# A change to a kernel

A Trainium2 kernel in Tile for eight cores. Each change is traced through the code before it is run; then its result is given, and at the end why.

## The inputs

From the reference program:

~~~python
D_MODEL = 1024
BATCH = 1
SEQ = 1024
DEPTH = 1
HEAD_DIM = 64
HEADS_PER_GROUP = 8
DILATED_GROUPS = ((128, 1), (512, 4), (2048, 16))
N_ATTN_HEADS = HEADS_PER_GROUP * len(DILATED_GROUPS)
ATTN_QKV_WIDTH = N_ATTN_HEADS * HEAD_DIM
ATTN_OUT_WIDTH = HEADS_PER_GROUP * HEAD_DIM
N_FOURIER_GROUPS = 4
FOURIER_GROUP_DIM = 128
FOURIER_WIDTH = N_FOURIER_GROUPS * FOURIER_GROUP_DIM
D_FF = 4 * D_MODEL
NUM_BUCKETS = 32
REL_MAX_DISTANCE = 1024
Q_OFF = 0
K_OFF = Q_OFF + ATTN_QKV_WIDTH
V_OFF = K_OFF + ATTN_QKV_WIDTH
F_OFF = V_OFF + ATTN_QKV_WIDTH
GA_OFF = F_OFF + FOURIER_WIDTH
GF_OFF = GA_OFF + D_MODEL
IN_WIDTH = GF_OFF + D_MODEL
DEEPNORM_ALPHA = (2 * DEPTH) ** 0.25
DEEPNORM_BETA = (8 * DEPTH) ** -0.25
LN_EPS = 1e-5
NEG_INF = -1e30
kernel_name = "hybrid_fourier_dilated_attn_encoder"
_drawn_inputs = setup_float32
def setup_float32(seed: int = 0) -> dict:
    key = jax.random.key(0)
    ks = jax.random.split(key, 16)
    f32 = jnp.float32
    nrm = lambda k, shape, scale: jax.random.normal(k, shape, f32) * scale
    return {
        "x": nrm(ks[0], (BATCH, SEQ, D_MODEL), 1.0),
        "rel_bias": nrm(ks[1], (NUM_BUCKETS, N_ATTN_HEADS), 0.1),
        "w_in": nrm(ks[2], (DEPTH, D_MODEL, IN_WIDTH), D_MODEL ** -0.5),
        "w_fourier_out": nrm(ks[3], (DEPTH, FOURIER_WIDTH, D_MODEL), DEEPNORM_BETA * FOURIER_WIDTH ** -0.5),
        "w_attn_out": nrm(ks[4], (DEPTH, ATTN_OUT_WIDTH, D_MODEL), DEEPNORM_BETA * ATTN_OUT_WIDTH ** -0.5),
        "w_out": nrm(ks[5], (DEPTH, D_MODEL, D_MODEL), DEEPNORM_BETA * D_MODEL ** -0.5),
        "ln1_g": 1.0 + nrm(ks[6], (DEPTH, D_MODEL), 0.02),
        "ln1_b": nrm(ks[7], (DEPTH, D_MODEL), 0.02),
        "w_up": nrm(ks[8], (DEPTH, D_MODEL, D_FF), D_MODEL ** -0.5),
        "b_up": nrm(ks[9], (DEPTH, D_FF), 0.02),
        "w_down": nrm(ks[10], (DEPTH, D_FF, D_MODEL), DEEPNORM_BETA * D_FF ** -0.5),
        "b_down": nrm(ks[11], (DEPTH, D_MODEL), 0.02),
        "ln2_g": 1.0 + nrm(ks[12], (DEPTH, D_MODEL), 0.02),
        "ln2_b": nrm(ks[13], (DEPTH, D_MODEL), 0.02),
    }
def setup_float32(seed=0):
    import zlib
    import numpy as np
    out = dict(_drawn_inputs(seed))
    spreads = {}
    factors = {'rel_bias': 8.0,
     'w_attn_out': 3.436,
     'ln1_b': 2.766,
     'b_up': 4.658,
     'b_down': 3.946,
     'ln2_g': 2.889,
     'ln2_b': 2.747}
    for name, (base, spread) in spreads.items():
        noise = np.random.default_rng([zlib.crc32(name.encode()), seed]).standard_normal(out[name].shape)
        drawn = base * np.exp(spread * noise) if base else spread * noise
        out[name] = __import__('jax').numpy.asarray(drawn.astype(out[name].dtype))
    for name, factor in factors.items():
        out[name] = (out[name] * factor).astype(out[name].dtype)
    return out
def setup_inputs():
    return {k: jnp.asarray(v).astype(jnp.bfloat16) for k, v in setup_float32(0).items()}
~~~

## The kernel

This version passes the check below.

~~~python
import math
import numpy as np
import ml_dtypes
import concourse.bass as bass
from concourse import mybir
from concourse.masks import make_identity
BF = mybir.dt.bfloat16
F32 = mybir.dt.float32
ACT = mybir.ActivationFunctionType
OP = mybir.AluOpType
GROUPS = [list(range(8))]
ALPHA = 2.0 ** 0.25
MIX = 0.5 / ALPHA
EPS = 1e-5
NEG = -1e30
W = 384
CORES = ("core_a", "core_b", "hbm")
def input_shard_spec():
    return {
        "x": (None, None, CORES),
        "w_fourier_out": (None, None, CORES),
        "w_attn_out": (None, None, CORES),
        "w_up": (None, None, CORES),
        "b_up": (None, CORES),
        "w_down": (None, CORES, None),
    }
def _buckets(rel):
    n = np.abs(rel)
    n_f = np.maximum(n, 1).astype(np.float32)
    large = 8 + (np.log(n_f / 8) / math.log(1024 / 8) * 8).astype(np.int32)
    large = np.minimum(large, 15)
    return (np.where(rel > 0, 16, 0) + np.where(n < 8, n, large)).astype(np.int32)
def _bias_onehot():
    oh = np.zeros((33, 6, W), np.float32)
    for g, d in enumerate((1, 4, 16)):
        for rev in range(2):
            i = np.arange(W)
            rel = (192 - i) if rev else (i - 192)
            if g < 2:
                b, ok = _buckets(rel * d), np.abs(rel) <= 64
            else:
                b, ok = _buckets(rel // 2 * d), (rel % 2 == 0) & (np.abs(rel) <= 126)
            oh[b[ok], 3 * rev + g, i[ok]] = 1.0
            oh[32, 3 * rev + g, i[~ok]] = NEG
    return oh.reshape(33, 6 * W).astype(ml_dtypes.bfloat16)
def _chan_dft():
    ch = np.arange(64)[:, None]
    t = np.zeros((8, 64, 128), np.float64)
    for c in range(8):
        j = 2 * np.arange(64)[None, :] + c % 2
        a = 2 * np.pi * ((ch * j) % 128) / 128
        t[c, :, 0:64] = np.cos(a) * MIX / math.sqrt(128)
        t[c, :, 64:128] = np.sin(a) * MIX / math.sqrt(128)
    return t.reshape(8 * 64, 128).astype(ml_dtypes.bfloat16)
def _fold_sign():
    s = np.ones((8, 128), np.float32)
    s[1::2] = -1.0
    return s.reshape(1024, 1)
def _seq_dft():
    s = np.arange(512)
    a = 2 * np.pi * ((s[:, None] * s[None, :]) % 1024) / 1024
    t = np.stack([np.cos(a) / 32, np.sin(a) / 32], 0)
    return t.reshape(1024, 512).astype(ml_dtypes.bfloat16)
def _f32_consts():
    c = np.zeros((128, 198), np.float32)
    signs = ((1, -1, 1, -1), (1, 1, -1, -1), (1, -1, -1, 1))
    for n, o, at in ((32, 0, lambda b, t: 32 * b + t), (16, 131, lambda b, t: 4 * t + b)):
        for b in range(4):
            for t in range(n):
                for b2 in range(4):
                    c[at(b, t), o + at(b2, t)] = 0.25
                for j in range(3):
                    c[at(b, t), o + 4 * n + j] = signs[j][b]
    return c
def _tail_onehot():
    c = np.zeros((128, 6, 64), np.float32)
    for k in range(4):
        for p in range(128):
            c[p, k, 4 * (p % 16) + k] = 1.0
        for s in range(2):
            for u in range(16):
                c[32 * k + 16 * s + u, 4 + s, 4 * u + k] = 1.0
    return c.reshape(128, 384).astype(ml_dtypes.bfloat16)
def _red_onehot():
    c = np.zeros((128, 2, 32), np.float32)
    for s in range(2):
        for p in range(128):
            c[p, s, 16 * s + p % 16] = 1.0
    return c.reshape(128, 64).astype(ml_dtypes.bfloat16)
def _alt():
    r = np.where(np.arange(512) % 2 == 0, 1.0, -1.0) / 32
    return r.reshape(1, 512).astype(ml_dtypes.bfloat16)
def _weave(a, b):
    n, m = len(a), len(b)
    j = 0
    for i, f in enumerate(a):
        f()
        while j < m and (j + 1) * n <= (i + 1) * m:
            b[j]()
            j += 1
    for f in b[j:]:
        f()
def kernel(tc, ins, outs):
    with tc.manual_schedule():
        _kernel(tc, ins, outs)
def _kernel(tc, ins, outs):
    nc = tc.nc
    out = outs[0]
    oh_d = nc.inline_tensor(_bias_onehot(), name="oh_d")
    cd_d = nc.inline_tensor(_chan_dft(), name="cd_d")
    sd_d = nc.inline_tensor(_seq_dft(), name="sd_d")
    fc_d = nc.inline_tensor(_f32_consts(), name="fc_d")
    ro_d = nc.inline_tensor(_red_onehot(), name="ro_d")
    to_d = nc.inline_tensor(_tail_onehot(), name="to_d")
    al_d = nc.inline_tensor(_alt(), name="al_d")
    fl_d = nc.inline_tensor(np.eye(128, dtype=np.float32)[::-1].astype(ml_dtypes.bfloat16), name="fl_d")
    sg_d = nc.inline_tensor(_fold_sign(), name="sg_d")
    with (
        tc.sbuf_pool(name="sb", bufs=1) as sb,
        tc.sbuf_pool(name="wk", bufs=2) as wk,
        tc.psum_pool(name="ps", bufs=1) as ps,
        tc.tile_pool(name="dr", bufs=1, space=bass.MemoryType.DRAM) as dr,
        nc.allow_non_contiguous_dma(reason="small strided loads"),
        nc.allow_low_precision(reason="bf16 max"),
    ):
        def mm_tile(dt=F32, n=512):
            return ps.tile([128, n], dt, name="mm", tag="mm", bufs=3)
        def s_tile():
            return ps.tile([128, 512], F32, name="s", tag="s", bufs=3)
        def acc_tile():
            return ps.tile([128, 512], F32, name="acc", tag="acc", bufs=1)
        def sm_tile(shape, dt=F32):
            return ps.tile(shape, dt, name="sm", tag="sm", bufs=1)
        wz = sb.tile([128, 512], BF, name="wz")
        nc.vector.memset(wz[:], 0.0)
        def warm(n, w):
            pw = s_tile()
            for i in range(n):
                nc.tensor.matmul(pw[:, 0:w], wz[:, 0:128], wz[:, 0:w], start=True, stop=True, skip_group_check=True)
        warm(5, 512)
        w_in = ins["w_in"][0].rearrange("(k p) c -> p k c", p=128)
        tab = sb.tile([33, 3], BF, name="tab")
        nc.vector.memset(tab[32:33], 1.0)
        xk = sb.tile([128, 8, 128], BF, name="xk")
        nc.sync.dma_start(out=xk[:], in_=ins["x"][0].rearrange("(p t) d -> p t d", t=8))
        pid = nc.sync.partition_id()
        oh = sb.tile([33, 6 * W], BF, name="oh", tag="early2")
        flip = sb.tile([128, 128], BF, name="flip")
        nc.scalar.dma_start(out=oh[:], in_=oh_d[:, :])
        nc.scalar.dma_start(out=flip[:], in_=fl_d[:, :])
        wq = sb.tile([128, 8, 3, 128], BF, name="wq", tag="wqh", bufs=2)
        wv = sb.tile([128, 8, 3, 64], BF, name="wv", tag="wqh", bufs=2)
        def load_qk(g, c):
            o = 1536 * c + 512 * g
            nc.sync.dma_start(out=wq[:, :, g, 64 * c:64 * c + 64], in_=w_in[:, :, o:o + 512][:, :, bass.ds(pid * 64, 64)])
        load_qk(0, 0)
        load_qk(0, 1)
        nc.sync.dma_start(
            out=tab[0:32],
            in_=ins["rel_bias"].rearrange("b (g h) -> b g h", h=8)[:, :, bass.ds(pid, 1)].rearrange("b g o -> b (g o)"),
        )
        load_qk(1, 0)
        ident = sb.tile([128, 128], BF, name="ident")
        make_identity(nc, ident[:])
        V = sb.tile([128, 3, 8, 128], BF, name="V")
        nc.vector.memset(V[:, :, :, 64:128], 1.0)
        Q = sb.tile([65, 3, 1024], BF, name="Q")
        K = sb.tile([65, 3, 1024], BF, name="K", tag="kk")
        xm = sb.tile([128, 1024], BF, name="xm")
        xT = sb.tile([128, 8, 1024], BF, name="xT", tag="xt")
        big = sb.tile([128, 8, 1024], BF, name="bigr", tag="big")
        mTs = [sb.tile([128, 2, 8, 32], BF, name=f"mTall{h}") for h in range(2)]
        hTs = [sb.tile([128, 2, 8, 256], BF, name=f"hT{h}") for h in range(2)]
        cm = tc.collective(replica_groups=GROUPS, shared_outs=[xT[:], big[:], mTs[0][:], mTs[1][:], hTs[0][:]], sems=13)
        cc = cm.__enter__()
        def send(i, dst, src, cc=cc, **kw):
            inc = cc.remote_dma_broadcast_einops(dst, src, remote_sem=cc.sems[i], **kw)
            cc.wait_inc(cc.sems[i], inc, acquire=[dst])
        ag = dict(repeat="R p f -> S p R f")
        a2a = dict(rearrange="R p S t -> S p R t")
        px = mm_tile(BF, 1024)
        for t in range(8):
            nc.tensor.transpose(px[:, t * 128:(t + 1) * 128], xk[:, t, :], ident[:])
        def evac_x(cp, a, b):
            cp(xm[:, a:b].rearrange("c (p t) -> c p t", t=8), px[:].rearrange("c (t p) -> c p t", t=8)[:, a // 8:b // 8, :])
        evac_x(nc.vector.tensor_copy, 0, 256)
        nc.vector.memset(wq[0:1, 0, 1, 64:65], 0.0)
        evac_x(nc.scalar.copy, 256, 512)
        evac_x(nc.vector.tensor_copy, 512, 1024)
        nc.vector.memset(wq[0:1, 0, 2, 0:1], 0.0)
        for i, (a, b) in enumerate(((0, 256), (256, 512), (512, 1024))):
            send(i, xT[:, :, a:b], xm[:, a:b], **ag)
        load_qk(1, 1)
        load_qk(2, 0)
        load_qk(2, 1)
        mhalf = sb.tile([128, 2], F32, name="mhalf")
        nc.gpsimd.memset(mhalf[:], -0.5)
        mvs = [sb.tile([128, 6], F32, name=f"mv{i}") for i in range(9)]
        for mv in mvs:
            nc.gpsimd.memset(mv[:, 5:6], math.sqrt(EPS))
        for mv in mvs[0:4]:
            nc.gpsimd.memset(mv[:, 5:6], math.sqrt(EPS) / ALPHA)
        mvh = [sb.tile([128, 2, 6], BF, name=f"mvh{i}") for i in range(7)]
        for i in range(7):
            root = math.sqrt(EPS) / (ALPHA if i < 4 else 1.0)
            high = float(ml_dtypes.bfloat16(root))
            nc.gpsimd.memset(mvh[i][:, 0, 5:6], high)
            nc.gpsimd.memset(mvh[i][:, 1, 5:6], root - high)
        wf = sb.tile([128, 8, 128], BF, name="wf")
        sg = sb.tile([128, 1], F32, name="sg")
        cd = sb.tile([128, 128], BF, name="cd")
        u_sb = sb.tile([128, 1024], BF, name="u_sb")
        vT = sb.tile([128, 1024], BF, name="vT")
        ue = sb.tile([128, 512], BF, name="ue", tag="ue")
        uo = sb.tile([128, 512], BF, name="uo")
        al = sb.tile([128, 512], BF, name="al")
        z1 = sb.tile([128, 64], BF, name="z1")
        mneg = sb.tile([128, 128], BF, name="mneg")
        wg = sb.tile([128, 8, 2, 128], BF, name="wg")
        sd = sb.tile([128, 2, 4, 512], BF, name="sd", tag="sdd")
        wy = sb.tile([128, 8, 128], BF, name="wy")
        wo = sb.tile([128, 8, 1024], BF, name="wo")
        xo = sb.tile([128, 2, 8, 64], BF, name="xo")
        wu = sb.tile([128, 8, 512], BF, name="wu")
        wd = sb.tile([128, 4, 1024], BF, name="wd")
        def own_order(t, g, n):
            if g == 0:
                return t[:, 512 * n:512 * n + 512]
            m = 64 if g == 2 else 128
            return t.rearrange("c (r p) -> c p r", p=2 * m)[:, m * n:m * n + m, :]
        def by_class(t, g):
            return t if g == 0 else t.rearrange("c (p r) -> c p r", r=8 if g == 2 else 4)
        def evac_qk(n, g, p):
            cp = nc.vector.tensor_copy if g == 1 and n == 0 else nc.scalar.copy
            cp(own_order(Q[0:64, g, :], g, n), by_class(p[0:64, :], g))
            cp(own_order(K[0:64, g, :], g, n), by_class(p[64:128, :], g))
        def proj_qk(n, g):
            p = mm_tile()
            def mm(k):
                nc.tensor.matmul(p[:], wq[:, k, g, :], xT[:, k, n * 512:(n + 1) * 512], start=k == 0, stop=k == 7)
                if k == 7:
                    evac_qk(n, g, p)
            return [lambda k=k: mm(k) for k in range(8)]
        def toks(t, g, i):
            if g == 0:
                return t[:, 128 * i:128 * i + 128]
            if g == 1:
                s = 512 * (i // 4) + i % 4
                return t[:, s:s + 509:4]
            return t[:, i:i + 1017:8]
        mall = sb.tile([128, 24], F32, name="mall")
        def first_pass(g, i, dst):
            if g == 0:
                lo, hi = max(0, 128 * i - 64), min(1024, 128 * i + 192)
                kk, b0 = K[0:65, 0, lo:hi], lo - (128 * i - 64)
                bias = BN[:, 0, b0:b0 + hi - lo]
                n = hi - lo
                qq = Q[0:65, 0, 128 * i:128 * i + 128]
            elif g == 1:
                h, r = divmod(i, 4)
                kk = K[0:65, 1, 256 * r + 64 * h:256 * r + 64 * h + 192]
                qq = Q[0:65, 1, 256 * r + 128 * h:256 * r + 128 * h + 128]
                bias = BN[:, 1, 64 - 64 * h:256 - 64 * h]
                n = 192
            else:
                kk, qq = K[0:65, 2, 128 * i:128 * i + 128], Q[0:65, 2, 128 * i:128 * i + 128]
                bias = BN[:, 2, 64:192]
                n = 128
            nc.tensor.matmul(dst[:, 0:n], qq, kk, start=True, stop=True, skip_group_check=True)
            c = g * 8 + i
            def reduce():
                junk = wk.tile([128, 256], BF, name="junk", tag="junk")
                nc.vector.tensor_tensor_reduce(junk[:, 0:n], dst[:, 0:n], bias, 1.0, NEG, OP.add, OP.max, mall[:, c:c + 1])
            return reduce
        def first_pass_pairs(g):
            def pair(i):
                st = s_tile()
                r0 = first_pass(g, i, st[:, 0:256])
                r1 = first_pass(g, i + 1, st[:, 256:512])
                r0()
                r1()
            return [lambda i=i: pair(i) for i in range(0, 8, 2)]
        def proj_v(g):
            p = mm_tile()
            def mm(i, k):
                nc.tensor.matmul(p[:, 64 * i:64 * i + 64], toks(xT[:, k, :], g, i), wv[:, k, g, :], start=k == 0, stop=k == 7, skip_group_check=True)
                if i == 7 and k == 7:
                    (nc.vector.tensor_copy if g else nc.scalar.copy)(V[:, g, :, 0:64], p[:].rearrange("p (i c) -> p i c", i=8))
            return [lambda i=i, k=k: mm(i, k) for i in range(8) for k in range(8)]
        def run(*lists):
            for l in lists:
                for f in l:
                    f()
        def proj_qk0(g, i, p):
            for k in range(8):
                nc.tensor.matmul(p[:, 256 * i:256 * i + 256], wq[:, k, g, :], xT[:, k, 256 * i:256 * i + 256], start=k == 0, stop=k == 7, skip_group_check=True)
            if i:
                evac_qk(0, g, p)
        vsb = sb.tile([1, 6, W], BF, name="vsb", tag="early")
        def bias_rows(a, b):
            for i in range(a, b):
                p = s_tile()
                nc.tensor.matmul(p[0:1, 0:W], tab[:, i % 3:i % 3 + 1], oh[:, i * W:(i + 1) * W], start=True, stop=True)
                if i % 2:
                    nc.scalar.activation(vsb[:, i, :], p[0:1, 0:W], ACT.Copy, scale=8.0)
                else:
                    nc.vector.tensor_scalar(vsb[:, i, :], p[0:1, 0:W], 8.0, None, OP.mult)
        warm(4, 512)
        pq = [mm_tile() for g in range(2)]
        bias_rows(0, 3)
        proj_qk0(0, 0, pq[0])
        bias_rows(3, 6)
        BT = sb.tile([128, 6, 256], BF, name="BT")
        va = vsb[:]
        for i in range(6):
            nc.gpsimd.dma_start(out=BT[:, i, :], in_=bass.AP(va.tensor, va.offset + W * i + 1, [list(va.ap[0]), [1, 128], [1, 256]]))
        nc.vector.memset(wv[0:1, 0, 0, 0:1], 0.0)
        nc.gpsimd.memset(Q[64:65], 0.0)
        nc.gpsimd.memset(cd[64:128], 0.0)
        for t in (ue, uo, u_sb, vT):
            nc.gpsimd.memset(t[64:128], 0.0)
        for t in (al, z1, mneg):
            nc.gpsimd.memset(t[:], 0.0)
        for g in range(3):
            o = 3072 + 512 * g
            nc.sync.dma_start(out=wv[:, :, g, :], in_=w_in[:, :, o:o + 512][:, :, bass.ds(pid * 64, 64)])
        nc.vector.memset(K[64:65], 1.0)
        proj_qk0(0, 1, pq[0])
        for i in range(2):
            proj_qk0(1, i, pq[1])
        fp0, fp1, fp2 = (first_pass_pairs(g) for g in range(3))
        nc.vector.memset(wf[0:1, 0, 0:1], 0.0)
        nc.sync.dma_start(out=wf[:], in_=w_in[:, :, 4608:5120][:, :, bass.ds((pid // 2) * 128, 128)])
        nc.sync.dma_start(out=sg[:], in_=sg_d[bass.ds(pid * 128, 128), :])
        nc.sync.dma_start(out=cd[0:64], in_=cd_d[bass.ds(pid * 64, 64), :])
        nc.sync.dma_start(out=al[0:1], in_=al_d[:, :])
        alc = sb.tile([128, 1], BF, name="alc")
        nc.sync.dma_start(out=alc[:], in_=al_d[0:1, 0:128].rearrange("o p -> p o"))
        for f in range(2):
            nc.sync.dma_start(out=sd[:, f], in_=sd_d[512 * f:512 * f + 512, :].rearrange("(t p) s -> p t s", p=128))
        for i in range(2):
            nc.sync.dma_start(out=wg[:, :, i, :], in_=w_in[:, :, 5120 + 1024 * i:6144 + 1024 * i][:, :, bass.ds(pid * 128, 128)])
        nc.sync.dma_start(out=wy[0:64], in_=ins["w_attn_out"][0].rearrange("(r e) c -> e r c", e=64))
        for i in range(2):
            nc.sync.dma_start(
                out=wy[64:128, i:8:2, :], in_=ins["w_fourier_out"][0].rearrange("(g m p) c -> m p g c", g=4, p=2)[:, i])
        def load_wo(i):
            nc.sync.dma_start(out=wo[:, 2 * i:2 * i + 2], in_=ins["w_out"][0, 256 * i:256 * i + 256].rearrange("(k p) c -> p k c", p=128))
        fc = sb.tile([128, 198], F32, name="fc")
        nc.sync.dma_start(out=fc[:], in_=fc_d[:, :])
        fch = sb.tile([128, 131], BF, name="fch")
        run(proj_qk(1, 0), proj_qk(1, 1))
        fp01 = fp0 + fp1
        BN = sb.tile([128, 3, 256], BF, name="BN")
        def unflip(a, b):
            p = s_tile()
            for j in range(a, b):
                nc.tensor.matmul(p[:, 256 * (j - a):256 * (j - a) + 256], flip[:], BT[:, j, :], start=True, stop=True, skip_group_check=True)
            nc.vector.tensor_copy(BN[:, a:b, :].rearrange("p g j -> p (g j)"), p[:, 0:256 * (b - a)])
        unflip(0, 2)
        unflip(2, 3)
        _weave(proj_qk(0, 2) + proj_qk(1, 2), fp01)
        pp = nc.gpsimd.partition_id()
        for h in range(2):
            nc.gpsimd.tensor_copy(xo[:, h], xT[:, :, 512 * h:512 * h + 512][:, :, bass.ds(pp * 64, 64)])
        w64 = sb.tile([128, 8, 64], BF, name="w64")
        nc.gpsimd.tensor_scalar(w64[:], wf[:, :, 64:128], sg[:, 0:1], None, OP.mult)
        nc.gpsimd.tensor_tensor(w64[:], w64[:], wf[:, :, 0:64], OP.add)
        def proj_u():
            p = mm_tile()
            def mm(k):
                for n in range(2):
                    nc.tensor.matmul(p[64 * n:64 * n + 64, :], w64[:, k, :], xT[:, k, n * 512:(n + 1) * 512], start=k == 0, stop=k == 7, skip_group_check=True)
                if k == 7:
                    for n in range(2):
                        nc.scalar.copy(u_sb[0:64, 512 * n:512 * n + 512], p[64 * n:64 * n + 64, :])
            return [lambda k=k: mm(k) for k in range(8)]
        mrow = sb.tile([65, 24, 128], BF, name="mrow", tag="early")
        def negate(a, b):
            nc.vector.tensor_scalar(mneg[:, a:b], mall[:, a:b], -1.0, None, OP.mult)
        def flatten(a, b):
            pm = sm_tile([128, 128], BF)
            nc.tensor.transpose(pm[:], mneg[:], ident[:])
            mT = sb.tile([24, 128], BF, name=f"mT{a}")
            nc.vector.tensor_copy(mT[0:b], pm[0:b])
            nc.gpsimd.dma_start(out=mrow[64:65, a:b], in_=mT[a:b])
        mr0 = mrow[64:65, 0:8, :].rearrange("o a b -> o (a b)")
        mr1 = mrow[64:65, 8:16, :].rearrange("o (h r) p -> o h p r", h=2)
        mr2 = mrow[64:65, 16:24, :].rearrange("o r n -> o n r")
        mt = sb.tile([65, 1024], BF, name="mt", tag="early2")
        def union01(h):
            sl = slice(512 * h, 512 * h + 512)
            nc.vector.tensor_tensor(
                mt[64:65, sl].rearrange("o (p r) -> o p r", r=4), mr0[:, sl].rearrange("o (p r) -> o p r", r=4), mr1[:, h], OP.min)
        negate(0, 16)
        v0, v1, u = proj_v(0), proj_v(1), proj_u()
        run(v0[0:32])
        flatten(0, 16)
        _weave(v0[32:64], fp2)
        negate(16, 24)
        run(v1[0:32])
        flatten(16, 24)
        union01(0)
        nc.gpsimd.memset(wo[0:1, 0, 0:1], 0.0)
        for i in range(4):
            load_wo(i)
        gb = sb.tile([128, 5, 256], BF, name="gb")
        def load_gb(i, nm):
            for c in range(4):
                nc.sync.dma_start(out=gb[32 * c:32 * c + 32, i, :], in_=ins[nm][0:1, 256 * c:256 * c + 256].to_broadcast([32, 256]))
        load_gb(0, "ln1_g")
        load_gb(1, "ln1_b")
        bu16 = sb.tile([128, 4], BF, name="bu16")
        nc.sync.dma_start(out=bu16[:], in_=ins["b_up"][0].rearrange("(m p) -> p m", p=128))
        ro = sb.tile([128, 2, 32], BF, name="ro")
        nc.sync.dma_start(out=ro[:].rearrange("p s t -> p (s t)"), in_=ro_d[:, :])
        load_gb(2, "b_down")
        load_gb(3, "ln2_g")
        load_gb(4, "ln2_b")
        to = sb.tile([128, 6, 64], BF, name="to")
        nc.sync.dma_start(out=to[:].rearrange("p s t -> p (s t)"), in_=to_d[:, :])
        gb2 = sb.tile([64, 2, 256], BF, name="gb2")
        for i, nm in enumerate(("ln2_g", "ln2_b")):
            for c in range(4):
                nc.sync.dma_start(out=gb2[c:c + 61:4, i, :], in_=ins[nm][0:1, 256 * c:256 * c + 256].to_broadcast([16, 256]))
        nc.scalar.preload_act_table_set("natural_log_exp_and_others")
        run(u)
        tgs = {}
        def gate(h, i):
            p = mm_tile()
            def mm(k):
                nc.tensor.matmul(p[:], wg[:, k, i, :], xT[:, k, 512 * h:512 * h + 512], start=k == 0, stop=k == 7)
            def act():
                tg = sb.tile([128, 512], BF, name=f"tg{h}{i}")
                nc.scalar.activation(tg[:], p[:], ACT.Tanh, scale=0.5)
                tgs[h, i] = tg
            return [lambda k=k: mm(k) for k in range(8)], act
        def union_max(h):
            sl = slice(512 * h, 512 * h + 512)
            nc.vector.tensor_tensor(
                Q[64:65, 0, sl].rearrange("o (n r) -> o n r", r=8), mt[64:65, sl].rearrange("o (n r) -> o n r", r=8), mr2[:, 64 * h:64 * h + 64, :], OP.min)
            nc.vector.tensor_copy(own_order(Q[64:65, 1, :], 1, h), by_class(Q[64:65, 0, sl], 1))
            nc.vector.tensor_copy(own_order(Q[64:65, 2, :], 2, h), by_class(Q[64:65, 0, sl], 2))
        tgs = {}
        aF = sb.tile([128, 1024], BF, name="aF")
        zc = sb.tile([128, 4, 64], BF, name="zc")
        zs = sb.tile([128, 4, 64], BF, name="zs")
        def fourier_channels():
            pz = mm_tile()
            for t in range(4):
                nc.tensor.matmul(pz[:, 64 * t:64 * t + 64], ue[:, 128 * t:128 * t + 128], cd[:, 0:64], start=True, stop=True, skip_group_check=True)
                nc.tensor.matmul(pz[:, 256 + 64 * t:320 + 64 * t], uo[:, 128 * t:128 * t + 128], cd[:, 64:128], start=True, stop=True, skip_group_check=True)
            pz1 = sm_tile([128, 64])
            nc.tensor.matmul(pz1[:], u_sb[:, 512:640], cd[:, 0:64], start=True, stop=True)
            nc.vector.tensor_copy(zc[:].rearrange("p t j -> p (t j)"), pz[:, 0:256])
            nc.vector.tensor_copy(zs[:].rearrange("p t j -> p (t j)"), pz[:, 256:512])
            nc.vector.tensor_copy(z1[0:1], pz1[0:1])
        eo = sb.tile([64, 512], F32, name="eo")
        def fourier_tokens():
            pf = mm_tile()
            tail = []
            def other_half():
                pe = tail[0]
                nc.vector.tensor_tensor(aF[64:128, 513:1024], pf[0:64, 511:0:-1], eo[:, 511:0:-1], OP.add)
                nc.vector.tensor_copy(aF[64:128, 512:513], pe[:])
                send(12, big[64:128, :, 512:1024], aF[64:128, 512:1024], **ag)
            def mm(t):
                nc.tensor.matmul(pf[0:64, :], zc[:, t, :], sd[:, 0, t, :], start=t == 0, stop=False, skip_group_check=True)
                nc.tensor.matmul(pf[64:128, :], zs[:, t, :], sd[:, 1, t, :], start=t == 0, stop=t == 3, skip_group_check=True)
            def last():
                nc.tensor.matmul(pf[0:64, :], z1[:], al[:], start=False, stop=True, skip_group_check=True)
                pe = sm_tile([64, 1])
                for t in range(4):
                    nc.tensor.matmul(pe[:], zc[:, t, :], alc[:], start=t == 0, stop=False)
                nc.tensor.matmul(pe[:], z1[:], al[:, 0:1], start=False, stop=True)
                nc.scalar.copy(eo[:], pf[64:128, :])
                nc.vector.tensor_tensor(aF[64:128, 0:512], pf[0:64, :], eo[:], OP.subtract)
                tail.append(pe)
                send(4, big[64:128, :, 0:512], aF[64:128, 0:512], **ag)
            return [lambda t=t: mm(t) for t in range(4)] + [last, other_half]
        def view(t, start, step, n):
            return t[:, start:start + step * (n - 1) + 1:step] if step > 1 else t[:, start:start + n]
        def banks(h):
            r, out = [], []
            for j in range(8):
                lo, hi = max(512 * h, 128 * j - 64), min(512 * h + 512, 128 * j + 192)
                if lo < hi:
                    r.append((j, lo, hi - lo, lo - (128 * j - 64)))
            while r:
                o, regs, adds = 0, [], []
                while r and o + r[0][2] <= 512:
                    j, lo, n, b0 = r.pop(0)
                    regs.append((0, j, 128 * j, lo, n, lo, 1, o))
                    adds.append((o, n, 1, BT[:, 3, b0:b0 + n]))
                    o += n
                out.append((regs, adds, o))
            for kt in range(2):
                lo, hi = max(128 * h, 128 * kt - 64), min(128 * h + 128, 128 * kt + 192)
                n, b0 = hi - lo, lo - (128 * kt - 64)
                regs = [(1, kt * 4 + rr, 256 * rr + 128 * kt, 256 * rr + lo, n, rr + 4 * lo, 4, rr * n) for rr in range(4)]
                out.append((regs, [(0, n, 4, BT[:, 4, b0:b0 + n])], 4 * n))
            regs = [(2, i, 128 * i, 128 * i + 64 * h, 64, 512 * h + i, 8, 64 * i) for i in range(8)]
            out.append((regs, [(0, 64, 8, BT[:, 5, 64 + 64 * h:128 + 64 * h])], 512))
            return out
        def second_pass(h):
            acc = acc_tile()
            bk = banks(h)
            pts = []
            def scores(bi):
                regs, adds, used = bk[bi]
                st = s_tile()
                for i, (o, n, m, bias) in enumerate(adds):
                    t = st[:, o:o + m * n].rearrange("p (m n) -> p m n", m=m)
                    nc.tensor.matmul(t, flip[:], bias.unsqueeze(1).to_broadcast([128, m, n]), start=i == 0, stop=False, skip_group_check=True)
                for i, (g, vt, k0, q0, n, s0, sp, o) in enumerate(regs):
                    nc.tensor.matmul(
                        st[:, o:o + n], K[0:65, g, k0:k0 + 128], Q[0:65, g, q0:q0 + n], start=False, stop=i == len(regs) - 1, skip_group_check=True)
                pt = wk.tile([128, 512], BF, name="pt", tag="pt", bufs=3)
                nc.scalar.activation(pt[:, 0:used], st[:, 0:used], ACT.Exp, scale=0.125)
                pts.append(pt)
            def values(bi):
                regs, adds, used = bk[bi]
                for ri, (g, vt, k0, q0, n, s0, sp, o) in enumerate(regs):
                    nc.tensor.matmul(
                        view(acc[:], s0 - 512 * h, sp, n), V[:, g, vt, :], pts[bi][:, o:o + n],
                        start=bi == 0 and ri == 0, stop=bi == len(bk) - 1 and ri == len(regs) - 1, skip_group_check=True)
            nb = len(bk)
            def step(b):
                if b < nb:
                    scores(b)
                if b >= 2:
                    values(b - 2)
            def divide():
                rec = wk.tile([64, 512], F32, name="rec", tag="rec", bufs=1)
                nc.scalar.activation(rec[:], acc[64:128, :], ACT.Ln)
                nc.scalar.activation(rec[:], rec[:], ACT.Exp, scale=-1.0)
                nc.vector.scalar_tensor_tensor(aF[0:64, 512 * h:512 * h + 512], acc[0:64, :], MIX, rec[:], OP.mult, OP.mult)
            return [lambda b=b: step(b) for b in range(nb + 2)], divide
        def merge(h):
            ya, yf = mm_tile(), mm_tile()
            c = slice(512 * h, 512 * h + 512)
            for r in range(8):
                nc.tensor.matmul(ya[:], wy[0:64, r, :], big[0:64, r, c], start=r == 0, stop=r == 7)
                nc.tensor.matmul(yf[:], wy[64:128, r, :], big[64:128, r, c], start=r == 0, stop=r == 7)
            m1 = wk.tile([128, 2, 8, 32], BF, name="m1", tag="m1", bufs=1)
            m2 = wk.tile([128, 2, 8, 32], BF, name="m2", tag="m2", bufs=1)
            mg = sb.tile([128, 2, 8, 32], BF, name=f"mg{h}")
            def part(t, q):
                return t.rearrange("p (s q t) -> p q s t", s=8, q=2)[:, q]
            for q in range(2):
                nc.vector.scalar_tensor_tensor(m1[:, q], part(tgs[h, 0][:], q), 1.0, part(ya[:], q), OP.add, OP.mult)
                nc.vector.scalar_tensor_tensor(m2[:, q], part(tgs[h, 1][:], q), 1.0, part(yf[:], q), OP.add, OP.mult)
                nc.vector.tensor_tensor(mg[:, q], m1[:, q], m2[:, q], OP.add)
                send((10 if h else 5) + q, mTs[h][:, q], mg[:, q], **a2a)
        def ln_a(r, mv, o=0, pair=False):
            st6 = ln_stats(r)
            return ln_aggr(st6, mv, o, pair)
        def ln_stats(r):
            st6 = wk.tile([128, 6], F32, name="st6", tag="st6")[0:r.shape[0]]
            nc.vector.bn_stats(st6, r)
            return st6
        def ln_aggr(st6, mv, o=0, pair=False):
            n = st6.shape[0]
            nc.vector.bn_aggr(mv[0:n, 0:2], st6)
            if not pair:
                nc.vector.tensor_tensor(mv[0:n, 2:5], mv[0:n, 0:1].to_broadcast([n, 3]), fc[0:n, o + n:o + n + 3], OP.mult)
                return mv[0:n]
            m2 = mvh[mvs.index(mv)]
            nc.vector.tensor_copy(m2[:, 0, 0:2], mv[:, 0:2])
            nc.vector.tensor_tensor(m2[:, 1, 0:2], mv[:, 0:2], m2[:, 0, 0:2], OP.subtract)
            nc.vector.tensor_tensor(
                m2[:, :, 2:5], m2[:, :, 0:1].to_broadcast([128, 2, 3]), fch[:, 128:131].unsqueeze(1).to_broadcast([128, 2, 3]), OP.mult)
            return m2
        def ln_b(mv, o=0, pst=None):
            n = mv.shape[0]
            pst = sm_tile([128, 6]) if pst is None else pst
            if len(mv.shape) == 3:
                for i in range(2):
                    nc.tensor.matmul(pst[:, 0:6], fch[:, 0:128], mv[:, i, :], start=i == 0, stop=i == 1)
                return pst[:, 0:6]
            nc.tensor.matmul(pst[0:n, 0:6], fc[0:n, o:o + n], mv, start=True, stop=True)
            return pst[0:n, 0:6]
        def ln_c(r, gs, dst, pst):
            a, b, c = ln_steps(r, gs, dst, pst)
            a()
            b()
            return c
        def ln_steps(r, gs, dst, pst):
            n = r.shape[0]
            rstd = wk.tile([128, 1], F32, name="rstd", tag="rstd", bufs=3)[0:n]
            t = wk.tile([128, 256], F32, name="lnt", tag="lnt", bufs=3)[0:n]
            def scale():
                vv = wk.tile([128, 1], F32, name="vv", tag="vv")[0:n]
                jk = wk.tile([128, 4], F32, name="jk", tag="jk")[0:n]
                sv = wk.tile([128, 4], F32, name="sv", tag="sv")[0:n]
                nc.vector.tensor_copy(sv, pst[:, 2:6])
                nc.vector.tensor_tensor_reduce(jk, sv, sv, 1.0, pst[:, 1:2], OP.mult, OP.add, vv)
                nc.gpsimd.tensor_tensor(rstd, vv, mhalf[0:n, 0:1], OP.pow)
            return (
                scale,
                lambda: nc.vector.scalar_tensor_tensor(t, r, pst[:, 0:1], gs[0], OP.subtract, OP.mult),
                lambda: nc.vector.scalar_tensor_tensor(dst, t, rstd[:, 0:1], gs[1], OP.mult, OP.add))
        hss = [sb.tile([128, 2, 256], BF, name=f"hs{h}") for h in range(2)]
        hls = [sb.tile([128, 2, 8, 32], BF, name=f"hl{h}") for h in range(2)]
        hb2 = sb.tile([128, 4, 2, 256], BF, name="hb2")
        def out_proj(h, q):
            po = s_tile()
            r1s[h, q] = po[:, 0:256]
            def mm(r):
                for c in range(4):
                    nc.tensor.matmul(
                        po[32 * c:32 * c + 32, 0:256], mTs[h][:, q, r, :], wo[:, r, 256 * c:256 * c + 256],
                        start=r == 0, stop=r == 7, skip_group_check=True)
                for k in range(8 if r == 0 else 0):
                    c, o = k // 2, 128 * (k % 2)
                    nc.tensor.matmul(
                        po[32 * c:32 * c + 32, o:o + 128], xo[:, h, k, 32 * q:32 * q + 32], ident[:], start=False, stop=False, skip_group_check=True)
            return [lambda r=r: mm(r) for r in range(8)]
        r1s = {}
        def ln1_c(h, q, pst):
            return ln_c(r1s[h, q], (gb[:, 0, :], gb[:, 1, :]), hss[h][:, q, :], pst)
        def ln1_t(h, q):
            pt = mm_tile(BF, 512)
            for c in range(2):
                nc.tensor.transpose(pt[:, c * 128:(c + 1) * 128], hss[h][:, q, c * 128:(c + 1) * 128], ident[:])
            dst = hls[h][:, q].rearrange("p (b c) t -> p c b t", c=2)
            src = pt[:, 0:256].rearrange("p (c b t) -> p c b t", c=2, b=4)
            nc.vector.tensor_copy(dst, src)
        def residual2(h):
            for q in range(2):
                i = 2 * h + q
                hb = wk.tile([128, 256], F32, name="hb", tag="hb")
                nc.vector.scalar_tensor_tensor(hb[:], hss[h][:, q, :], ALPHA, gb[:, 2, :], OP.mult, OP.add)
                nc.gpsimd.tensor_copy(hb2[:, i, 0, :], hb[:])
                nc.gpsimd.tensor_tensor(hb2[:, i, 1, :], hb[:], hb2[:, i, 0, :], OP.subtract)
        nc.gpsimd.memset(uo[0:64, 0:1], 0.0)
        nc.gpsimd.tensor_copy(ue[0:64, 0:1], u_sb[0:64, 0:1])
        nc.gpsimd.tensor_tensor(ue[0:64, 1:512], u_sb[0:64, 1:512], u_sb[0:64, 1023:512:-1], OP.add)
        nc.gpsimd.tensor_tensor(uo[0:64, 1:512], u_sb[0:64, 1:512], u_sb[0:64, 1023:512:-1], OP.subtract)
        union_max(0)
        pv = mm_tile()
        for k in range(8):
            for n in range(2):
                nc.tensor.matmul(pv[64 * n:64 * n + 64, :], wv[:, k, 2, :], xT[:, k, n * 512:(n + 1) * 512], start=k == 0, stop=k == 7, skip_group_check=True)
        for n in range(2):
            nc.vector.tensor_copy(own_order(vT[0:64], 2, n), by_class(pv[64 * n:64 * n + 64, :], 2))
        steps, divide = second_pass(0)
        run(steps[0:2])
        run(v1[32:])
        fourier_channels()
        run(steps[2:3])
        pv2 = mm_tile()
        for i in range(8):
            nc.tensor.matmul(pv2[:, 64 * i:64 * i + 64], vT[:, 128 * i:128 * i + 128], ident[:, 0:64], start=True, stop=True, skip_group_check=True)
        nc.vector.tensor_copy(V[:, 2, :, 0:64], pv2[:].rearrange("p (i c) -> p i c", i=8))
        run(steps[3:4])
        ft = fourier_tokens()
        run(ft[0:5], steps[4:5])
        g0, act0 = gate(0, 0)
        run(g0[0:1], steps[5:])
        divide()
        send(3, big[0:64, :, 0:512], aF[0:64, 0:512], **ag)
        run(ft[5:])
        union01(1)
        union_max(1)
        run(g0[1:], [act0])
        g1, act1 = gate(0, 1)
        run(g1, [act1])
        steps, divide = second_pass(1)
        run(steps[0:1])
        merge(0)
        bu = sb.tile([128, 4], F32, name="bu")
        nc.gpsimd.tensor_copy(bu[:], bu16[:])
        nc.gpsimd.tensor_copy(fch[:], fc[:, 0:131])
        nc.vector.memset(wu[0:1, 0, 0:1], 0.0)
        for i in range(2):
            nc.sync.dma_start(out=wu[:, 4 * i:4 * i + 4], in_=ins["w_up"][0, 512 * i:512 * i + 512].rearrange("(k p) c -> p k c", p=128))
        g0, act0 = gate(1, 0)
        g1, act1 = gate(1, 1)
        run(steps[1:4], g0[0:1])
        run(out_proj(0, 0))
        mv0 = ln_a(r1s[0, 0], mvs[0])
        run(out_proj(0, 1))
        run(g0[1:2])
        end = ln1_c(0, 0, ln_b(mv0))
        st6 = ln_stats(r1s[0, 1])
        end()
        mv1 = ln_aggr(st6, mvs[1])
        run(g0[2:8], [act0])
        run(g1[0:1])
        ln1_t(0, 0)
        send(7, hTs[0][:, 0], hls[0][:, 0].rearrange("p b t -> p (b t)"), **ag)
        run(steps[4:5])
        end = ln1_c(0, 1, ln_b(mv1))
        end()
        run(g1[1:7])
        ln1_t(0, 1)
        send(8, hTs[0][:, 1], hls[0][:, 1].rearrange("p b t -> p (b t)"), **ag)
        run(g1[7:8], [act1])
        nc.scalar.preload_act_table_set("natural_log_exp_and_others")
        nc.vector.memset(wd[0:1, 0, 0:1], 0.0)
        for i in range(2):
            nc.sync.dma_start(out=wd[:, 2 * i:2 * i + 2], in_=ins["w_down"][0, 256 * i:256 * i + 256].rearrange("(k p) c -> p k c", p=128))
        residual2(0)
        e_all = sb.tile([128, 8, 1024], BF, name="e_all", tag="xt")
        oa = sb.tile([128, 4, 8, 256], BF, name="oa", tag="big")
        dd = sb.tile([128, 4, 1024], BF, name="dd", tag="sdd")
        os_ = sb.tile([128, 4, 256], BF, name="os_")
        h1s = [sb.tile([128, 4, 512], BF, name=f"h1{h}", tag="wqh", bufs=2) for h in range(2)]
        def mlp_up(h, m, split=False):
            p0 = mm_tile()
            p1 = mm_tile() if split else None
            a = wk.tile([128, 512], BF, name="a", tag="a")
            def part(q):
                c = slice(0, 256) if split else slice(256 * q, 256 * q + 256)
                o = (p1 if split and q else p0)[:, c].rearrange("p (s r u) -> p s r u", s=2, r=8)
                for k in range(8):
                    r = hTs[h][:, q, :, 32 * k:32 * k + 32].rearrange("p r (s u) -> p s r u", s=2)
                    nc.tensor.matmul(o, wu[:, k, m * 128:(m + 1) * 128], r, start=k == 0, stop=k == 7, skip_group_check=True)
                if split:
                    nc.scalar.activation(a[:, 256 * q:256 * q + 256], (p1 if q else p0)[:, 0:256], ACT.Relu, bias=bu[:, m:m + 1])
                elif q:
                    nc.scalar.activation(a[:], p0[:], ACT.Relu, bias=bu[:, m:m + 1])
                if q:
                    nc.vector.tensor_tensor(h1s[h][:, m, :], a[:], a[:], OP.mult)
            return [lambda q=q: part(q) for q in range(2)]
        def mlp_down(cc, h, s):
            d = dd[:, s, :]
            last = h == 1 and s == 3
            j = 4 * h + s
            p0, p1 = s_tile() if j in (0, 3) else mm_tile(), acc_tile() if s % 2 else mm_tile() if j else s_tile()
            p2 = mm_tile() if last else p1
            def exchange(a, b, i):
                dst = e_all[:, j, a:b]
                inc = cc.remote_dma_broadcast_einops(dst, d[:, a:b], remote_sem=cc.sems[i], rearrange="R (S t) f -> S (R t) f", sizes={"t": 16})
                cc.wait_inc(cc.sems[i], inc, acquire=[dst])
            def mm(c, m):
                w = h1s[h][:, m, 128 * s:128 * s + 128]
                if c and last:
                    nc.tensor.matmul(p1[:, 0:256], w, wd[:, m, 512:768], start=m == 0, stop=m == 3)
                    nc.tensor.matmul(p2[:, 0:256], w, wd[:, m, 768:1024], start=m == 0, stop=m == 3)
                else:
                    nc.tensor.matmul((p1 if c else p0)[:], w, wd[:, m, 512 * c:512 * c + 512], start=m == 0, stop=m == 3)
            def first():
                nc.scalar.copy(d[:, 0:512], p0[:])
                if last:
                    exchange(0, 512, j)
            def second():
                if last:
                    nc.vector.tensor_copy(d[:, 512:768], p1[:, 0:256])
                    nc.scalar.copy(d[:, 768:1024], p2[:, 0:256])
                    exchange(512, 1024, 14)
                else:
                    (nc.scalar.copy if j in (1, 6) else nc.vector.tensor_copy)(d[:, 512:1024], p1[:])
                    exchange(0, 1024, j)
            def part(i):
                a, b = ((0, 4), (4, 5), (5, 8))[i]
                seq = ((0, 0), (0, 1), (0, 2), (1, 0), (1, 1), (1, 2), (0, 3), (1, 3)) if s == 0 else [(c, m) for c in range(2) for m in range(4)]
                for c, m in seq[a:b]:
                    mm(c, m)
                    if (c, m) == ((0, 3) if s == 0 else (1, 0)):
                        first()
                if i == 2:
                    second()
            return [lambda i=i: part(i) for i in range(3)]
        def fin_start(h, q):
            pr = s_tile()
            for i in range(2):
                nc.tensor.matmul(pr[:, 0:256], ident[:], hb2[:, 2 * h + q, i, :], start=i == 0, stop=False, skip_group_check=True)
            return pr
        def reduce(pr, h, s):
            for c in range(4):
                nc.tensor.matmul(
                    pr[32 * c:32 * c + 32, 0:256], ro[:, s % 2, :], e_all[:, 4 * h + s, 256 * c:256 * c + 256],
                    start=False, stop=s % 2 == 1, skip_group_check=True)
        def fin_c(h, q, pr, pst):
            return ln_steps(pr[:, 0:256], (gb[:, 3, :], gb[:, 4, :]), os_[:, 2 * h + q, :], pst)
        def fin_send(cc, h, q):
            i = 2 * h + q
            send(8 + i, oa[:, i], os_[:, i, :], cc=cc, **ag)
            for c in range(4):
                o = out[0, 512 * h:512 * h + 512, 256 * c:256 * c + 256].rearrange("(r q t) f -> q t r f", r=8, q=2)
                nc.sync.dma_start(out=o[q], in_=oa[32 * c:32 * c + 32, i])
        os2 = sb.tile([64, 2, 256], BF, name="os2", tag="ue")
        oa2 = oa[0:64, 3, :, :], sb.tile([64, 8, 256], BF, name="oa2", tag="kk")[:]
        def tail_start(s):
            pr = s_tile()
            for i in range(2):
                nc.tensor.matmul(pr[0:64, 0:256], to[:, 4 + s, :], hb2[:, 3, i, :], start=i == 0, stop=False, skip_group_check=True)
            return pr[0:64, 0:256]
        def tail_reduce(pr, s, c):
            for b in (2 * c, 2 * c + 1):
                nc.tensor.matmul(pr, to[:, b, :], e_all[:, 6 + s, 256 * b:256 * b + 256], start=False, stop=b == 3, skip_group_check=True)
        def tail_c(pr, s, pst):
            return ln_steps(pr, (gb2[:, 0, :], gb2[:, 1, :]), os2[:, s, :], pst)
        def tail_send(cc, s):
            dst = oa2[s]
            o = out[0, 512:1024, :].rearrange("(r q s u) (b f) -> q s (u b) r f", r=8, q=2, s=2, b=4)[1, s]
            if s == 0:
                send(11, dst, os2[:, 0, :], cc=cc, **ag)
                nc.scalar.dma_start(out=o, in_=dst)
                return
            for i in range(2):
                p = slice(32 * i, 32 * i + 32)
                send(15 + i, dst[p], os2[p, 1, :], cc=cc, **ag)
            for i in range(2):
                p = slice(32 * i, 32 * i + 32)
                (nc.scalar if i else nc.sync).dma_start(out=o[p], in_=dst[p])
        u0, u1 = mlp_up(0, 0, True), mlp_up(0, 1, True)
        run(u0[0:1], u1[0:1], steps[5:6], u0[1:], steps[6:])
        divide()
        send(9, big[0:64, :, 512:1024], aF[0:64, 512:1024], **ag)
        run(u1[1:])
        run(mlp_up(0, 2))
        run(mlp_up(0, 3))
        merge(1)
        cm.__exit__(None, None, None)
        with tc.collective(replica_groups=GROUPS, shared_outs=[e_all[:], oa[:], oa2[1], hTs[1][:]], sems=17, stream="mlp") as cc:
            run(mlp_down(cc, 0, 0))
            run(out_proj(1, 0))
            mv0 = ln_a(r1s[1, 0], mvs[2], 0, True)
            run(out_proj(1, 1))
            d = mlp_down(cc, 0, 1)
            run(d[0:1])
            end = ln1_c(1, 0, ln_b(mv0))
            st6 = ln_stats(r1s[1, 1])
            end()
            mv1 = ln_aggr(st6, mvs[3], 0, True)
            run(d[1:])
            d = mlp_down(cc, 0, 2)
            run(d[0:1])
            ln1_t(1, 0)
            send(12, hTs[1][:, 0], hls[1][:, 0].rearrange("p b t -> p (b t)"), cc=cc, **ag)
            run(d[1:2])
            end = ln1_c(1, 1, ln_b(mv1))
            end()
            run(d[2:])
            d = mlp_down(cc, 0, 3)
            run(d[0:1])
            ln1_t(1, 1)
            send(13, hTs[1][:, 1], hls[1][:, 1].rearrange("p b t -> p (b t)"), cc=cc, **ag)
            run(d[1:])
            residual2(1)
            u0, u1 = mlp_up(1, 0, True), mlp_up(1, 1, True)
            run(u0[0:1])
            pr = fin_start(0, 0)
            reduce(pr, 0, 0)
            reduce(pr, 0, 1)
            mv = ln_a(pr[:, 0:256], mvs[4], 0, True)
            run(u1[0:1], u0[1:])
            run(fin_c(0, 0, pr, ln_b(mv)))
            fin_send(cc, 0, 0)
            pr = fin_start(0, 1)
            reduce(pr, 0, 2)
            reduce(pr, 0, 3)
            run(u1[1:])
            mv = ln_a(pr[:, 0:256], mvs[5], 0, True)
            run(mlp_up(1, 2))
            run(fin_c(0, 1, pr, ln_b(mv)))
            fin_send(cc, 0, 1)
            run(mlp_up(1, 3))
            run(mlp_down(cc, 1, 0))
            run(mlp_down(cc, 1, 1))
            pr = fin_start(1, 0)
            prt = [tail_start(i) for i in range(2)]
            run(mlp_down(cc, 1, 2))
            reduce(pr, 1, 0)
            reduce(pr, 1, 1)
            mv = ln_a(pr[:, 0:256], mvs[6])
            d = mlp_down(cc, 1, 3)
            run(d[0:1])
            qs = fin_c(1, 0, pr, ln_b(mv))
            run(qs[0:2], d[1:], qs[2:])
            fin_send(cc, 1, 0)
            for c in range(2):
                tail_reduce(prt[0], 0, c)
            mv = ln_a(prt[0], mvs[7], 131)
            for c in range(2):
                tail_reduce(prt[1], 1, c)
            t0 = tail_c(prt[0], 0, ln_b(mv, 131, mm_tile()))
            st6 = ln_stats(prt[1])
            t0[0]()
            mv = ln_aggr(st6, mvs[8], 131)
            t1 = tail_c(prt[1], 1, ln_b(mv, 131, acc_tile()))
            t0[1]()
            t1[0]()
            t0[2]()
            tail_send(cc, 0)
            t1[1]()
            t1[2]()
            tail_send(cc, 1)
~~~

## The check

Each version is built for the chip and then run in the instruction-level simulator with its race detector on. The run must end, and the outputs must be finite and agree with the reference within bounds. A version can fail by a data race, a semaphore race, a deadlock, NaN or inf, wrong values, a read of memory that it has not written, or a refusal by the build. The simulator fills memory that was never written with NaN and refuses most reads of bytes that still belong to an earlier tile. Tile gives a tile its slot at its first write; tiles of one tag take their slots in the order in which the code first writes them, while other ready work may be reordered; a deadlock over slots is found when the kernel is built.

## Change 1, to the kernel above

~~~diff
--- before.py
+++ after.py
@@ -602,7 +602,7 @@
                 lambda: nc.vector.scalar_tensor_tensor(dst, t, rstd[:, 0:1], gs[1], OP.mult, OP.add))
         hss = [sb.tile([128, 2, 256], BF, name=f"hs{h}") for h in range(2)]
         hls = [sb.tile([128, 2, 8, 32], BF, name=f"hl{h}") for h in range(2)]
-        hb2 = sb.tile([128, 4, 2, 256], BF, name="hb2")
+        hb2 = sb.tile([128, 4, 256], BF, name="hb2")
         def out_proj(h, q):
             po = s_tile()
             r1s[h, q] = po[:, 0:256]
@@ -628,15 +628,7 @@
             nc.vector.tensor_copy(dst, src)
         def residual2(h):
             for q in range(2):
-                i = 2 * h + q
-                hb = wk.tile([128, 256], F32, name="hb", tag="hb")
-                nc.vector.scalar_tensor_tensor(hb[:], hss[h][:, q, :], ALPHA, gb[:, 2, :], OP.mult, OP.add)
-                nc.gpsimd.tensor_copy(hb2[:, i, 0, :], hb[:])
-                nc.gpsimd.tensor_tensor(hb2[:, i, 1, :], hb[:], hb2[:, i, 0, :], OP.subtract)
-        nc.gpsimd.memset(uo[0:64, 0:1], 0.0)
-        nc.gpsimd.tensor_copy(ue[0:64, 0:1], u_sb[0:64, 0:1])
-        nc.gpsimd.tensor_tensor(ue[0:64, 1:512], u_sb[0:64, 1:512], u_sb[0:64, 1023:512:-1], OP.add)
-        nc.gpsimd.tensor_tensor(uo[0:64, 1:512], u_sb[0:64, 1:512], u_sb[0:64, 1023:512:-1], OP.subtract)
+                nc.vector.scalar_tensor_tensor(hb2[:, 2 * h + q], hss[h][:, q, :], ALPHA, gb[:, 2, :], OP.mult, OP.add)
         union_max(0)
         pv = mm_tile()
         for k in range(8):
@@ -765,8 +757,7 @@
             return [lambda i=i: part(i) for i in range(3)]
         def fin_start(h, q):
             pr = s_tile()
-            for i in range(2):
-                nc.tensor.matmul(pr[:, 0:256], ident[:], hb2[:, 2 * h + q, i, :], start=i == 0, stop=False, skip_group_check=True)
+            nc.tensor.matmul(pr[:, 0:256], ident[:], hb2[:, 2 * h + q, :], start=True, stop=False, skip_group_check=True)
             return pr
         def reduce(pr, h, s):
             for c in range(4):
@@ -785,8 +776,7 @@
         oa2 = oa[0:64, 3, :, :], sb.tile([64, 8, 256], BF, name="oa2", tag="kk")[:]
         def tail_start(s):
             pr = s_tile()
-            for i in range(2):
-                nc.tensor.matmul(pr[0:64, 0:256], to[:, 4 + s, :], hb2[:, 3, i, :], start=i == 0, stop=False, skip_group_check=True)
+            nc.tensor.matmul(pr[0:64, 0:256], to[:, 4 + s, :], hb2[:, 3, :], start=True, stop=False, skip_group_check=True)
             return pr[0:64, 0:256]
         def tail_reduce(pr, s, c):
             for b in (2 * c, 2 * c + 1):
~~~

### Trace

1. The diff, in its order.
   - `hb2` shrinks from `[128, 4, 2, 256]` to `[128, 4, 256]` BF, so 4096 bytes a partition become 2048. It keeps its own default tag in pool `sb`.
   - `residual2` loses the F32 tile `hb` (tag `hb` in `wk`) and two GpSimd operations. One VectorE `scalar_tensor_tensor` now writes `hb2[:, 2 * h + q]` directly.
   - The same hunk deletes four GpSimd lines after `residual2`: `memset(uo[0:64, 0:1], 0.0)`, `tensor_copy(ue[0:64, 0:1], u_sb[0:64, 0:1])`, and the two `tensor_tensor` lines that write `ue[0:64, 1:512]` and `uo[0:64, 1:512]`.
   - `fin_start` replaces two accumulating matmuls into tag `s` by one with `start=True, stop=False`.
   - `tail_start` does the same with `to[:, 4 + s, :]` and `hb2[:, 3, :]`.

2. The shape of `hb2` against all its uses. `residual2(0)` writes indices 0 and 1; `residual2(1)` writes 2 and 3, each `[128, 256]`. The readers are `fin_start(0, 0)` (index 0), `fin_start(0, 1)` (index 1), `fin_start(1, 0)` (index 2) and `tail_start(0)` and `tail_start(1)` (index 3). Does any reader keep the old four-dimensional index? Both changed functions use a three-dimensional index, `hb2[:, 2 * h + q, :]` and `hb2[:, 3, :]`, and no other line reads `hb2`. All four index planes are written in full before their reads, and the shapes agree at 256 columns.

3. The new VectorE operation. `hb2[:, 2 * h + q]` is a `[128, 256]` bf16 SBUF output; the inputs are `hss[h][:, q, :]` and `gb[:, 2, :]`, both bf16 in SBUF starting at partition 0, with the immediate `ALPHA`. The two tensor inputs start in the same quadrant. `gb[:, 2, :]` is filled by `load_gb(2, "b_down")`, four DMAs of 32 partitions covering all 128. `hss[h][:, q]` is written by the third callable that `ln_steps` returns, which `end()` runs: `end` for h=0 precedes `residual2(0)`, and both calls of `end()` for h=1 precede `residual2(1)`. The operation is legal and its inputs exist.

4. Does dropping the low half of the residual move the values far? The residual was held as a high bf16 plus a low bf16 remainder; now it is one rounding to bf16, about 2^-9 relative. The output tile `os_` is itself bf16, so this loss is of the size of the final rounding. Nothing here suggests values outside a bf16 tolerance.

5. The accumulation flags. In `fin_start` the one matmul has `start=True` over `pr[:, 0:256]`, all four quadrants. It clears the bits of that bank and sets them on the 256 columns. `reduce` then issues matmuls with `start=False` into `pr[32 * c:32 * c + 32, 0:256]`, for c = 0 to 3. The Trainium skill's page on PSUM says a matmul without the first flag adds where the bit is set, so all four quadrants accumulate onto the residual. In `tail_start` the output is 64 partitions, two quadrants, and `tail_reduce` writes the same 64 partitions with `start=False` for b = 0 to 3. Formerly the first of two carried the start flag; now the only one does. The groups are well formed.

6. The removed tile `hb` had no other user, and tag `hb` in `wk` is not shared, so no slot wait of another tag hung on it. SBUF use falls.

7. The deleted fold lines. Who else writes `ue` and `uo`? The declarations are `ue = sb.tile([128, 512], BF, name="ue", tag="ue")` and `uo = sb.tile([128, 512], BF, name="uo")`. The remaining write is in `for t in (ue, uo, u_sb, vT): nc.gpsimd.memset(t[64:128], 0.0)`, which covers partitions 64 to 127 only. The loop just after it clears `al`, `z1` and `mneg`, not these. A search of the rest finds no further write to `ue[0:64]` or `uo[0:64]`: `proj_u` writes `u_sb[0:64, ...]`, and `evac_x`, `union_max` and the rest do not name them. The tile `os2` shares tag `ue` but is a later tile, written in the tail.

8. Who reads those bytes? `fourier_channels` is still called, after `run(v1[32:])`. Its loop for t = 0 issues `nc.tensor.matmul(pz[:, 0:64], ue[:, 0:128], cd[:, 0:64], start=True, ...)` and `nc.tensor.matmul(pz[:, 256:320], uo[:, 0:128], cd[:, 64:128], ...)`. For t = 1 the columns are 128 to 255, and for t = 3 they are 384 to 511. Each stationary operand spans all 128 partitions, so each reads partitions 0 to 63 of `ue` or `uo`. In the old code those held the sum and difference of `u_sb` columns 1 to 511 and 1023 down to 513; in the new code nothing has put anything there.

9. Could the zero rows of `cd` mask this? `cd[64:128]` is zeroed, which matches partitions 64 to 127, where `ue` is also zero. The unwritten rows 0 to 63 meet `cd[0:64]`, the cosine and sine table. The contraction therefore takes unwritten bytes with live coefficients, and a NaN would survive even a zero coefficient. The mask does not apply.

10. Could an earlier tile's data sit in the slot, giving finite values? Tag `ue` has no tile before `ue`, and `uo` has a tag of its own. No earlier tile has written their bytes, so no ownership refusal arises; the lower rows are simply bytes never written, which the simulator has filled with NaN.

11. What would follow downstream? `pz` feeds `zc` and `zs`, these feed `pf`, then `aF[64:128]`, which `send(4, ...)` broadcasts into `big`, and `merge` folds it into every token of `mg`. Any NaN would reach all of the output. The first event, though, is the read itself, at the t = 0 matmul in `fourier_channels`.

12. Does the deletion remove ordering that something else used? The other consumer of `u_sb` is `pz1`, reading `u_sb[:, 512:640]`, written by `proj_u` on ScalarE with the rest zeroed on GpSimd; its dependency is its own. No deadlock or race appears from the removal.

13. Weighing. The residual simplification holds on shape, legality and accumulation. The fold deletion is certain on every schedule: `ue[0:64]` and `uo[0:64]` are read by eight matmuls and written by none. The forecast is a failure by a read of never-written memory, met at the first matmul of `fourier_channels`; a report of NaN from the same bytes is the nearest alternative.

Verdict before the run: it reads memory that it has not written, or goes out of bounds (chance of passing: 2 in 100).

### Result

The version read memory that it had not written, or went out of bounds.

~~~text
concourse.bass_interp.WorkerFailure: Worker process crashed during simulation: 1 (exit code 1), 2 (exit code 1), 3 (exit code 1), 4 (exit code 1), 5 (exit code 1), 6 (exit code 1), 7 (exit code 1), 8 (exit code 1)
Worker 1 raised RuntimeError: Attempt to read data for sbuf tensor ue_223 (id: 46) accessed memory that's partially uninitialized
(The other workers' errors are in this exception's `raised`, and on stderr.)
~~~

## Trying a fix

Steps 7 and 8 found this fault: the message's sbuf tensor `ue_223` is the tile `ue`, and "partially uninitialized" fits rows 64 to 127 being zeroed while rows 0 to 63 lost their writers. `uo` has the same gap. The repair has to restore the four deleted GpSimd lines.

~~~diff
--- before.py
+++ after.py
@@ -630,4 +630,8 @@
             for q in range(2):
                 nc.vector.scalar_tensor_tensor(hb2[:, 2 * h + q], hss[h][:, q, :], ALPHA, gb[:, 2, :], OP.mult, OP.add)
+        nc.gpsimd.memset(uo[0:64, 0:1], 0.0)
+        nc.gpsimd.tensor_copy(ue[0:64, 0:1], u_sb[0:64, 0:1])
+        nc.gpsimd.tensor_tensor(ue[0:64, 1:512], u_sb[0:64, 1:512], u_sb[0:64, 1023:512:-1], OP.add)
+        nc.gpsimd.tensor_tensor(uo[0:64, 1:512], u_sb[0:64, 1:512], u_sb[0:64, 1023:512:-1], OP.subtract)
         union_max(0)
         pv = mm_tile()
~~~

Column 0 and columns 1 to 511 of `ue[0:64]` and `uo[0:64]` are written again before `fourier_channels` reads them, exactly as in the passing version. The single-plane `hb2` stays. What remains at risk is its one bf16 rounding before the second normalization, about 2^-9 relative, against bounds that are not printed; the accumulation groups still open with a start flag. A second, hidden fault looks unlikely. Chance of passing: 88 in 100.

The patched version passed the check.

The run confirms that the four restored lines, together, remove the failure; the patched version was not run on a chip. The patch cures the fault by writing rows 0 to 63 of `ue` and `uo` again. It gives up only the deletion of the folds, while the single-plane `hb2` and its one-matmul starts stay. No run restored the `ue` and `uo` lines separately. No other place needs mending.

## Why change 1 failed

The rule, from the check's text, is that a version can fail by a read of bytes that the kernel has not written. Before the change, the four GpSimd lines wrote all 512 columns of `ue[0:64]` and `uo[0:64]` ahead of `fourier_channels`. A chip would be harmed too, by the code: the matmul would multiply whatever SBUF held by the live table in `cd[0:64]`, giving a wrong Fourier branch (not run).

The trace in hindsight. The forecast was right. Steps 7 and 8 decided it, and step 9 rightly rules out masking by the zero rows of `cd`.

One count holds on checking: step 13's "read by eight matmuls" is four of `ue` and four of `uo`.

Step 11 says NaN "would reach all of the output"; no run got that far. It also names only `send(4, ...)` for `aF[64:128]`: that send carries columns 0 to 511, and columns 512 to 1023 go in `send(12, ...)`.

The patched version keeps the single-bf16 `hb2` and the one-matmul starts, so its pass bears out the conclusions of steps 2 to 6 in the simulator: the residual rounded once stays within the bounds, and the accumulation groups and the removal of `hb` are sound there.

To carry over. When a diff that simplifies one function also removes neighbouring statements, list each tile region that those statements wrote and look for another writer before every remaining read. A memset of the other partitions of the same tile does not cover it.
